# One modulated transformer block with top-k attention, spatial gating and feed-forward

A Trainium2 kernel in Tile, and a series of changes to it. Each change is traced through the code, then its result is given.

The kernel normalises 512 rows of 1024 features and projects them into attention, indexer and gated-mixing inputs. It then adds a gated residual, runs a feed-forward of width 2816 and writes the second residual after a final norm scaled by `final_norm_g`. Large products split each fp32 operand into `hi` and `lo` F32R parts and sum three matmuls in PSUM (`mm3`); the feed-forward forms its blocks by sums and differences of sub-blocks in the loop `for q in range(-2, NQ)`. Many weights and modulation rows pass through one `stream` list, whose entries `ensure` loads ahead and prepares in order. SBUF tags such as `acc`, `E6` and `hi`, and PSUM tags `b0` to `b7`, have fixed slot counts, so a new tile of a tag waits until every access of the tile whose slot it takes is done.

## The inputs

The reference program's inputs, by name, type and shape:

~~~text
x: float32 [1, 512, 1024]
c: float32 [1, 1024]
positions: int32 [1, 512]
w_ada: float32 [1, 1024, 6144]
b_ada: float32 [1, 6144]
norm1_g: float32 [1, 1024]
w_in: float32 [1, 1024, 6216]
gmlp_ln_g: float32 [1, 1024]
gmlp_ln_b: float32 [1, 1024]
gmlp_w_s: float32 [1, 8, 128, 128]
gmlp_b_s: float32 [1, 8, 128]
idx_k_ln_g: float32 [1, 64]
idx_k_ln_b: float32 [1, 64]
w_proj_a: float32 [1, 1024, 1024]
w_proj_b: float32 [1, 1024, 1024]
w_out: float32 [1, 1024, 1024]
norm2_g: float32 [1, 1024]
w_ffn_in: float32 [1, 1024, 5632]
w_ffn_out: float32 [1, 2816, 1024]
final_norm_g: float32 [1024]
~~~

## The kernel

This version passes the check below. Parts that the changes do not touch are left out, as marked.

~~~python
import math
from collections import deque
from contextlib import ExitStack
import concourse.bass as bass
import concourse.tile as tile
from concourse import mybir
from concourse._compat import with_exitstack
F32 = mybir.dt.float32
F32R = mybir.dt.float32r
I32 = mybir.dt.int32
AF = mybir.ActivationFunctionType
OP = mybir.AluOpType
AX = mybir.AxisListType
S = 512
D = 1024
DFF = 2816
EPS = 1e-6
MAGIC = 12582912.0
TWO_PI = (6.28125, 0.0019350051879882812, 3.019813448190689e-07, 1.0253131677018246e-11)
FILL = -3.0e38
TAKEN = -3.39e38
NEG = -1e30
KZ = ([0, 1, 2, 3, 4, 5, 6, 7, 12, 13, 20], [8, 9, 10, 11, 16, 17, 18, 19, 14, 15, 21])
NZ = 6
def _plan():
    def quads(*starts):
        return [(k0, 4, ((c, 256),)) for c in starts for k0 in (0, 4)]
    def pairs(*starts):
        return [(k0, 2, ((c, 512),)) for c in starts for k0 in (0, 2, 4, 6)]
# ... lines 30 to 45 left out
def block_kernel(ctx: ExitStack, tc: tile.TileContext, x, w_in,
# ... lines 47 to 49 left out
    T, V, A, P, SY = nc.tensor, nc.vector, nc.scalar, nc.gpsimd, nc.sync
    ctx.enter_context(tc.manual_schedule())
    tiny = ctx.enter_context(tc.tile_pool(name="tiny", bufs=1))
    base = ctx.enter_context(tc.tile_pool(name="base", bufs=1))
    early = ExitStack()
    epool = early.enter_context(tc.tile_pool(name="early", bufs=1, space=bass.MemoryType.PSUM))
    psum = []
    x, out = x[0], out[0]
    def packed(ap, name):
# ... lines 59 to 66 left out
    HOME = {f"S2_{k}": 192 * (1 - k % 2) for k in range(8)} | {"E2": 0, "E3": 192, "E4": 0, "E7": 192, "E1": 0}
    def at_line(pool, tag, dims, dt, name, off=0):
        n = math.prod(dims)
        pad = (256 - HOME[tag]) % 256 or 192 if tag in HOME else 0
        t = pool.tile([128, n + pad // 4], dt, name=name, tag=tag, bufs=1)
        o = (off - HOME.get(tag, 0)) % 256 // 4
        letters = "abcd"[:len(dims)]
        return t[:, o:o + n].rearrange(f"p ({' '.join(letters)}) -> p {' '.join(letters)}",
                                       **dict(zip(letters[1:], dims[1:])))
    def bank(k, name="bank"):
        return psum[0].tile([128, 512], F32, name=name, tag=f"b{k}", bufs=1)
    def f(ap):
        return ap.bitcast(F32)
    def rows_bcast(vec, n):
        return bass.AP(tensor=vec.tensor, offset=vec.offset, ap=[[0, 128], [1, n]])
    def mm3(o, wl, rl, start, stop, **kw):
        (wh, wlo), (rh, rlo) = wl, rl
        T.matmul(o, wh, rh, start=start, stop=False, **kw)
        T.matmul(o, wh, rlo, start=False, stop=False, **kw)
        T.matmul(o, wlo, rh, start=False, stop=stop, **kw)
    stream, wseq, chunk = [], [], {}
    st = dict(prep=0, limit=1 << 30)
    RAWB = 3
    mrot = [0]
    def add_w(src, kts, c0, n, lo=None, where=None):
        stream.append(dict(kind="w", src=src, kts=kts, c0=c0, n=n, lo=lo or V, where=where))
        wseq.append(len(stream) - 1)
        return len(stream) - 1
    def add_m(dma, fn, early=False, mid=True):
        stream.append(dict(kind="m", fn=fn, dma=dma, early=early, mid=not early and mid))
        return len(stream) - 1
    def issue(i):
        e = stream[i]
        if e["kind"] == "m" and e["early"]:
            k = mrot[0]
            mrot[0] += 1
            raw = s2pair(k % 8, F32).rearrange("p a n -> p (a n)")
        elif e["kind"] == "m" and e["mid"]:
            raw = mid.tile([128, 1024], F32, name="mraw", tag=e["mid"], bufs=1)
        else:
            raw = base.tile([128, 1024], F32, name="raw", tag="raw", bufs=RAWB)
        e["raw"] = raw
        if e["kind"] == "m":
            e["dma"](raw)
            return
        k0, nk, n = e["kts"][0], len(e["kts"]), e["n"]
        e["view"] = lambda t: t[:, :nk * n].rearrange("p (j n) -> p j n", j=nk)
        SY.dma_start(raw[:, :nk * n], e["src"](k0, nk, e["c0"] if isinstance(e["c0"], tuple) else ((e["c0"], n),)))
    def prep(i):
# ... lines 116 to 120 left out
        if e["where"] is None:
            hi = base.tile([128, 1024], F32R, name="hi", tag="hi", bufs=3)
            lo = base.tile([128, 1024], F32R, name="lo", tag="lo", bufs=3)
        elif isinstance(e["where"], tuple):
            hi, lo = (at_line(base, t, (1024,), F32R, "wx") for t in e["where"])
        else:
            t = at_line(ffn[0], e["where"], (2, 1024), F32R, "wx", 128 * (e["where"] == "E1"))
            hi, lo = t[:, 0], t[:, 1]
        if i == W1[0]:
            V.tensor_copy(hi[:, :m], e["raw"][:, :m])
# ... lines 131 to 137 left out
    def ensure(upto):
        upto = min(upto, len(stream) - 1, st["limit"] - 1)
        while True:
            for i in range(st["prep"], min(st["prep"] + 16, len(stream), st["limit"])):
                if "raw" in stream[i]:
                    continue
                if room(i):
                    issue(i)
                elif stream[i]["kind"] == "w" or not stream[i]["mid"]:
                    break
            if st["prep"] > upto:
                break
            prep(st["prep"])
            st["prep"] += 1
    def room(i):
        e = stream[i]
        pend = stream[st["prep"]:i]
        if e["kind"] == "m" and e["early"]:
            return sum(p["kind"] == "m" for p in pend) < 8
        if e["kind"] == "m" and e["mid"]:
            return all(p["kind"] == "w" for p in pend) and len(pend) <= 1
        return sum(p["kind"] == "w" or not (p["early"] or p["mid"]) for p in pend) < RAWB
    def get(i, ahead=2):
        k = wseq.index(i)
        ensure(wseq[min(k + ahead, len(wseq) - 1)])
        return chunk[i]
    cols = tiny.tile([128, 80], F32, name="cols")
# ... lines 165 to 169 left out
    ident = tiny.tile([128, 128], F32, name="ident")
    mid_stack = ExitStack()
    mid = mid_stack.enter_context(tc.tile_pool(name="mid", bufs=1))
    csb = base.tile([128, D], F32, name="csb", tag="csb", bufs=1)
    crow = mid.tile([128, D], F32, name="crow", tag="A0", bufs=1)[0:1]
    pack = mid.tile([128, 323], F32, name="pack", tag="A2", bufs=1)
    SY.dma_start(pack, small)
    A.dma_start(crow, c_row)
    vmid = mid_stack.enter_context(tc.tile_pool(name="vmid", bufs=1))
# ... lines 179 to 181 left out
    base.tile([128, 16], F32, name="fill")
    vmid.tile([128, 16], F32, name="fill")
    def s2pair(k, dt=F32R, name="s2"):
        return at_line(base, f"S2_{k}", (2, S), dt, f"{name}{k}")
    G1 = tiny.tile([128, 2, 8], F32, name="G1")
    Gc = tiny.tile([128, 2, 16], F32, name="Gc")
    Gg = tiny.tile([128, 2, 8], F32, name="Gg")
    gh = tiny.tile([128, 2, 8], F32R, name="gh")
    gl = tiny.tile([128, 2, 8], F32, name="gl")
    def mod_row(s, kt):
# ... lines 192 to 197 left out
        def dma(raw):
            SY.dma_start(raw, w_shsc[s * D + kt * 128:s * D + (kt + 1) * 128, :])
        def fn(raw):
            V.tensor_tensor_reduce(out=raw, in0=raw, in1=csb if s > 1 or kt else pc, scale=scale, scalar=init[:, k],
                                   op0=OP.mult, op1=OP.add, accum_out=o)
        return dma, fn
    def gate_cols(g, half):
        k = slice(4 * half, 4 * half + 4)
        V.tensor_copy(gh[:, g, k], Gg[:, g, k])
        V.tensor_sub(gl[:, g, k], Gg[:, g, k], f(gh[:, g, k]))
    def gate_diag(o, col, half):
        for j in range(4):
            A.activation(o[:, j * 128:(j + 1) * 128], ident, AF.Copy, scale=col[:, 4 * half + j:4 * half + j + 1])
    def gate_sum(g, half, dh, dl, b):
        p = bank(b, "mod")
        T.matmul(p, onesr, dh, start=True, stop=False)
        T.matmul(p, onesr, dl, start=False, stop=True)
        A.activation(gate_b[1 + g][:, half * 512:(half + 1) * 512], p, AF.Copy)
    def gate1_row(kt):
        dma, dot = mod_row(4, kt)
        def fn(raw):
            dot(raw)
            if kt % 4 == 3:
                half = kt // 4
                gate_cols(0, half)
                d = [base.tile([128, 512], F32R, name="dg", tag="acc", bufs=2) for _ in range(2)]
                gate_diag(d[0], f(gh[:, 0]), half)
                gate_diag(d[1], gl[:, 0], half)
                sec_done.append((half, tick[0] + 2, d))
        return dma, fn
    def group(src, c0, n=256, K=8, mods=None, pool=False, where=None, nm=1, mraw="A2"):
        ids = []
        for k0 in range(0, K, 4):
            ids.append(add_w(src, list(range(k0, min(K, k0 + 4))), c0, n,
                             P if pool == 2 or pool and k0 % 8 == 0 else V, where.pop(0) if where else None))
            for _ in range(nm if isinstance(nm, int) else nm[k0 // 4]):
                m = next(mods, None) if mods is not None else None
                if m is not None:
                    add_m(*m, mid=mods is mm_ and mraw)
        return ids
    W1M, W1 = [], []
    mods1 = [iter([mod_row(0, kt), mod_row(1, kt)]) for kt in range(8)]
    for c in "00w11w22w33w44w55w66w77w":
        if c == "w":
            W1.append(add_w(w_in, [len(W1)], ((3072, 256), (2048, 512)), 768, "later"))
        else:
            W1M.append(add_m(*next(mods1[int(c)]), True))
    W_Q = [group(w_in, 3584 + 256 * g) for g in range(2)]
    W_VKI = [add_w(w_in, kts, ((3328, 256), (4096, 72)), 328) for kts in ([0, 1, 2], [3, 4, 5], [6, 7])]
# ... lines 247 to 254 left out
    W_AV = [[add_w(w_in, [k0, k0 + 1], 1024 + 512 * h, 512, V if k0 % 4 else P) for k0 in range(0, 8, 2)] for h in range(2)]
    W_AU = [group(w_in, 256 * g, pool=2) for g in range(4)]
    W_GA, W_PA = [], []
# ... lines 258 to 260 left out
    W_GB = [group(w_in, 5192 + 256 * g, pool=2 * (g == 1), mods=mm_ if g else None, nm=(g > 1, 1), mraw=False)
# ... lines 262 to 265 left out
    W_PB = [group(w_pb, 256 * g, mods=mm_, nm=((0, 1), (1, 1), (1, 0), (0, 0))[g], mraw="k_hi") for g in range(4)]
    W_O = [add_w(w_o, [k0, k0 + 1], 512 * h, 512, V, where) for h, k0, where in
# ... lines 268 to 270 left out
    W_F = [group(w_ffn_in, c, where=wh) for c in (0, DFF)]
    st["limit"] = len(stream)
    dram = ctx.enter_context(tc.tile_pool(name="dram", bufs=1, space=bass.MemoryType.DRAM))
    wsum = {n: dram.tile([11 * 128, 512], F32, name=f"wsum{n}") for n in (1, 2, 3, 4)}
    W_Z = {}
    def wsum_at(n, c):
        k = 1 + (c < 5)
        return wsum[n][256 * c:256 * c + 128 * k].rearrange("(p r) n -> p (r n)", r=k)
    def add_z(key):
        W_Z[key] = []
        for c in range(NZ):
# ... lines 282 to 285 left out
            W_Z[key].append(add_w(src, [k0, k0 + 1][:1 + (c < 5)], c0, 512,
                                  where=("S2_4", "S2_5") if (key, c) == ((1, 1), NZ - 1) else None))
    for key in ((0, 0), 1, 2, (1, 0), 3, 4, (1, 1)):
        add_z(key)
    def wsum_steps():
        def step(c, *moves):
            def fn():
                for n, add, src in moves:
                    if isinstance(src, tuple):
                        src = w_ffn_out(KZ[src[0]][2 * c], 1 + (c < 5), ((512 * src[1], 512),))
                    else:
                        src = wsum_at(src, c)
                    if add:
                        P.dma_start(wsum_at(n, c), src, max_dma_last_dim=4096, accum_op=OP.add)
                    else:
                        P.dma_start(wsum_at(n, c), src, max_dma_last_dim=4096)
# ... lines 302 to 308 left out
    def wstep():
        fn = wsteps.pop(0) if wsteps else None
        if fn:
            k = 20 + sum(w is not None for w in wsteps)
            t = sm[:, k:k + 1]
            A.activation(t, cols[:, 58:59], AF.Copy)
            P.tensor_copy(t, t)
            fn()
    assert next(mm_, None) is None
    sec_done = []
    tick = [0]
    xt = []
    for i in range(4):
        t = base.tile([128, D], F32, name=f"x{i}", tag=f"X{i}", bufs=1)
        SY.dma_start(t, x[i * 128:(i + 1) * 128, :])
        xt.append(t)
    issue(W1M[0])
    issue(W1M[1])
    A.activation(ident, pack[:, 195:323], AF.Copy)
    A.activation(crow, crow, AF.Silu)
    V.tensor_copy(cols[:, 0:67], pack[:, 0:67])
    posi = pack[:, 67:195].bitcast(I32)
    sm = tiny.tile([128, 64], F32, name="sm")
    mhalf = tiny.tile([128, 8], F32, name="mhalf")
    ones = mid.tile([128, 128], F32, name="ones", tag="A3", bufs=1)
    onesr = tiny.tile([128, 128], F32R, name="onesr")
    P.memset(mhalf, -0.5)
    P.memset(ones, 1.0)
    V.tensor_copy(onesr, ones)
    def t512(name, dt=F32):
        return base.tile([128, 512], dt, name=name, tag="t512", bufs=3)
    def rstd(dst, src, n, scale):
        P.tensor_scalar(dst, src, scale, EPS, op0=OP.mult, op1=OP.add)
        P.tensor_tensor(dst, dst, mhalf[:, :n], op=OP.pow)
    def split(hi, lo, src):
        A.activation(hi, src, AF.Copy)
        V.tensor_sub(lo, src, f(hi))
    R = mid.tile([128, 6, 128], F32, name="ropes", tag="A1", bufs=1)
# ... lines 347 to 364 left out
    sn = mid.tile([128, 4, 128], F32, name="sn", tag="A2", bufs=1)
    tab = {"i": mid.tile([128, 2, S], F32, name="tab_i", tag="G2", bufs=1),
           "q": mid.tile([128, 2, S], F32, name="tab_q", tag="G3", bufs=1)}
    P.memset(tab["i"][:, 0], 1.0)
    P.memset(tab["i"][:, 1], 0.0)
    def sines():
        A.activation(sn[:, 0:3:2], nl[:, None, :].to_broadcast([128, 2, 128]), AF.Sin)
        A.activation(sn[:, 1], ang, AF.Sin, scale=-1.0)
        A.activation(sn[:, 3], ang, AF.Sin)
    def table_dma(kind, b):
        o = slice(b * 128, (b + 1) * 128)
        for h in range(2):
            if kind == "q":
                P.dma_start(tab["q"][h * 16:(h + 1) * 16, :, o], sn[b * 32:b * 32 + 16, 2 * h:2 * h + 2, :])
            else:
                for q in range(2):
                    P.dma_start(tab["i"][q * 64 + h * 8:q * 64 + h * 8 + 8, :, o],
                                sn[b * 32:b * 32 + 16:2, 2 * h:2 * h + 2, :])
    def run_chain(n):
        for _ in range(n):
            if chain:
                chain.pop(0)()
    junk = mid.tile([128, D], F32, name="junk", tag="P1", bufs=1)
    ss1 = sm[:, 0:4]
    for b_ in (bsc1, bsc2):
        V.tensor_scalar(b_, b_, 1.0, None, op0=OP.add)
    V.tensor_mul(bsc1, bsc1, n1c)
    V.tensor_mul(bsc2, bsc2, n2c)
    gate_b = {1: base.tile([128, D], F32, name="gate1b", tag="gate", bufs=1)}
    def sec_tasks(flush=False):
        tick[0] += 1
        while sec_done:
            half, t, d = sec_done[0]
            if t >= tick[0] and not flush:
                break
            sec_done.pop(0)
            gate_sum(0, half, *d, mbank[0])
    mbank = [7]
    def sw(k, dt, name):
        return base.tile([128, 4, S], dt, name=name, tag=f"SW{k}", bufs=1)
    hw = [sw(k, F32R, f"h{k}") for k in range(4)]
    hT = [(hw[kt // 4][:, kt % 4], hw[2 + kt // 4][:, kt % 4]) for kt in range(8)]
    hfs = {}
    def stage_T(kt):
        pt = bank(6, "xT") if kt else first_xT
        for i in range(4):
            if kt == 0 and i == 3:
                keep_warm(2)
            T.transpose(pt[:, i * 128:(i + 1) * 128], xt[i][:, kt * 128:(kt + 1) * 128], ident)
        return pt
    def stage_E(kt, pt):
        g, sh = G1[:, 1, kt:kt + 1], G1[:, 0, kt:kt + 1]
        A.activation(hT[kt][0], pt, AF.Identity, scale=g, bias=sh)
        hf = hfs[kt] = t512("hf")
        A.activation(hf, pt, AF.Identity, scale=g, bias=sh)
    warm = epool.tile([128, 512], F32, name="warm")
    epool.tile([128, 512], F32, name="none1")
    pc = epool.tile([128, D], F32, name="crow")
    epool.tile([128, D], F32, name="none2")
    first_xT = epool.tile([128, 512], F32, name="xT")
    def keep_warm(n):
        for _ in range(n):
            T.matmul(warm[:, :128], ident, ident, start=True, stop=True)
    for _ in range(9):
        T.matmul(warm[:, :128], ones, ones, start=True, stop=True)
    for h in range(2):
        T.matmul(pc[:, h * 512:(h + 1) * 512], ones[0:1, :], crow[:, h * 512:(h + 1) * 512], start=True, stop=True)
    keep_warm(9)
    def norm1(i):
        A.activation(junk, xt[i], AF.Square, accum_out=ss1[:, i:i + 1])
        rstd(ss1[:, i:i + 1], ss1[:, i:i + 1], 1, 1.0 / D)
    def scale_x(i, c0, c1):
        V.tensor_scalar(xt[i][:, c0:c1], xt[i][:, c0:c1], ss1[:, i:i + 1], None, op0=OP.mult)
    def act_scale(i, c):
        A.activation(xt[i][:, c], xt[i][:, c], AF.Copy, scale=ss1[:, i:i + 1])
    for i in range(4):
        norm1(i)
    run_chain(17)
    scale_x(0, 0, D)
    run_chain(2)
    scale_x(1, 0, 256)
    scale_x(2, 0, 256)
    act_scale(3, slice(0, 256))
    ensure(W1M[1])
    for h in range(2):
        A.activation(csb[:, h * 512:(h + 1) * 512], pc[:, h * 512:(h + 1) * 512], AF.Copy)
    ensure(W1[0])
    pt0 = stage_T(0)
    keep_warm(5)
    stage_E(0, pt0)
    early.close()
    psum.append(ctx.enter_context(tc.tile_pool(name="psum", bufs=1, space=bass.MemoryType.PSUM)))
    stream[W1[0]]["do"]()
    act_scale(1, slice(256, D))
    act_scale(2, slice(256, D))
    pk = [bank(4, "k0"), bank(5, "k1")]
    pq = [bank(i, f"q{i}") for i in range(4)]
    outs = pk + pq
    FIRST = [min(2 * kt + 3, 15) for kt in range(8)]
    BEHIND = [min(2 * kt + 4, 15) for kt in range(8)]
    ensure(W1M[2])
    for kt in range(8):
# ... lines 467 to 472 left out
        hh, hl = hT[kt]
        kw = dict(skip_group_check=True)
        for m in range(6):
            T.matmul(outs[m], wl[m][0], hh, start=kt == 0, stop=False, **kw)
# ... lines 477 to 487 left out
                act_scale(3, slice(256, D))
        else:
            ensure(W_Q[0][1])
        run_chain((0, 0, 0, 1, 1)[kt] if kt < 5 else 0)
        if kt == 4:
            sines()
            triu = mid.tile([128, 2, 128], F32, name="triu", tag="ql", bufs=2)[:, 0]
# ... lines 495 to 509 left out
    def rope_b(key):
        v, sh = rp[key]
        V.tensor_add(v, v, sh)
    kf = mid.tile([128, 2, S], F32, name="kf", tag="A0", bufs=1)
    qif = [mid.tile([128, 2, S], F32, name=f"qif{i}", tag=f"G{i}", bufs=1) for i in range(2)]
    qi_h = [s2pair(k, F32R, "qih") for k in (0, 1)]
    qi_l = [s2pair(k, F32R, "qil") for k in (2, 3)]
    qf = [base.tile([128, 2, S], F32, name=f"qf{g}", tag=f"X{g}", bufs=1) for g in range(4)]
# ... lines 518 to 522 left out
    def qi_a(m):
        rope_a(("qi", m), qif[m // 2][:, m % 2, 128:], "i", 128, 128)
# ... lines 525 to 534 left out
    k_hi = mid.tile([128, 2, S], F32R, name="k_hi", tag="k_hi", bufs=1)
    k_lo = mid.tile([128, 2, S], F32R, name="k_lo", tag="k_lo", bufs=1)
    k_pl = mid.tile([128, 2, 128], F32, name="k_pl")
    def k_a(h):
        rope_a(("k", h), kf[:32, h], "q", 32)
    def k_b(h):
        split(k_hi[:, h], k_lo[:, h], kf[:, h])
        A.activation(k_pl[:, h], kf[:, h, :128], AF.Copy)
    v_hi, v_lo = (vmid.tile([128, 4, 256], F32R, name=t, tag=t, bufs=1) for t in ("v_hi", "v_lo"))
    kit = mid.tile([128, 4, 64], F32, name="kit", tag="A1", bufs=1)
    kin = mid.tile([128, 4, 128], F32, name="kin", tag="A2", bufs=1)
    wi = mid.tile([128, 4, 8], F32, name="wi")
    bst = mid.tile([128, 4, 24], F32, name="bst")
    mv = tiny.tile([128, 4, 2], F32, name="mv")
# ... lines 549 to 566 left out
    ki_t = mid.tile([128, 2, S], F32R, name="ki_t", tag="A3", bufs=1)
# ... lines 568 to 570 left out
    def ki_T():
        kp.append(bank(6, "kiT"))
        for tk in range(4):
            T.transpose(kp[0][:, tk * 128:(tk + 1) * 128], kin[:, tk], ident)
    def ki_a():
        p = kp[0]
        kr.append(mid.tile([128, S], F32, name="kr", tag="A1", bufs=1))
        A.activation(kr[0], p, AF.Identity, scale=igc, bias=ibc)
        rope_a("ki", kr[0], "i", 128)
    def ki_b():
        rope_b("ki")
        split(ki_hi, ki_lo, kr[0])
    sco = [mid.tile([128, (i + 1) * 128], F32, name=f"sco{i}", tag=f"sco{i}", bufs=1) for i in range(4)]
# ... lines 584 to 607 left out
    def causal(i, fill):
        d = sco[i][:, i * 128:(i + 1) * 128]
        P.affine_select(d, d, pattern=[[-1, 128]], compare_op=OP.is_ge, fill=fill, base=0, channel_multiplier=1)
    m8s = {}
    def topk_max():
        for i in (3, 2, 1):
            m8s[i] = tiny.tile([128, 8], F32, name="m8", tag=f"m8_{i}", bufs=1)
            V.max(m8s[i], sco[i])
    def topk_replace():
        for i in (3, 2, 1):
            V.match_replace(out=sco[i], in_to_replace=m8s[i], in_values=sco[i], imm_value=TAKEN)
    def topk_end(i):
        V.tensor_scalar(sco[i], sco[i], -3.2e38, NEG, op0=OP.is_gt, op1=OP.mult)
# ... lines 621 to 623 left out
    def run_bg(us):
        while bg and us > 0:
            cost, fn = bg.popleft()
            fn()
            us -= cost
    def opt_b(ids, K, rhs, banks, evac, per_chunk=None, post=None, midway=None, step=None, ahead=2, t0=0):
        pb = [bank(b, "pb") for b in banks]
        for i in ids:
# ... lines 632 to 650 left out
            sec_tasks()
    def opt_a_mm(o, tk, hi, lo, kts, lhs, K, first=True):
        for j, kt in enumerate(kts):
            a = tuple(t[:, tk * 128:(tk + 1) * 128] for t in lhs[kt])
            mm3(o, a, (hi[:, j], lo[:, j]), kt == 0 and first, kt == K - 1, skip_group_check=True)
    GB_ = [0]
    def nbanks():
        GB_[0] ^= 1
        return (0, 1) if GB_[0] else (2, 3)
    iu = [0, 0]
    def idx_accs():
        while iu[1] < iu[0]:
            idx_acc(units[iu[1]])
            iu[1] += 1
    def idx_mms(n):
        while iu[0] < 24 and n:
            idx_mm(units[iu[0]])
            iu[0] += 1
            n -= 1
    def q_rope(m):
        rope_a(("q", m), qf[m // 2][:32, m % 2], "q", 32)
    qstep = [0, 0]
    QT = {0: [lambda: q_rope(0), lambda: k_a(0)],
# ... lines 674 to 688 left out
    def q_post():
        s = qstep[0] - 1
        if s >= 9:
            idx_mms(3)
# ... lines 693 to 702 left out
    def q_mid():
        if qstep[0] - 1 == 8:
            ki_T()
            ki_a()
            ki_b()
# ... lines 708 to 719 left out
    vg = [mid.tile([128, 2, D], F32, name=f"vg{i}", tag=f"P{i}", bufs=1) for i in range(2)]
    lng = mid.tile([128, D], F32, name="lng", tag="G0", bufs=1)
    lnb = mid.tile([128, D], F32, name="lnb", tag="G1", bufs=1)
    ws = mid.tile([128, 8, 128], F32, name="ws", tag="A0", bufs=1)
# ... lines 724 to 727 left out
    def load_bs():
        late["bsb"] = mid.tile([128, 8, 128], F32, name="bsb", tag="G3", bufs=1)
        P.dma_start(late["bsb"], bass.AP(tensor=gmlp_b_s.tensor, offset=gmlp_b_s.offset,
                                         ap=[[0, 128], [128, 8], [1, 128]]))
    def ws_mask():
        late["wmT"] = mid.tile([128, 8, 128], F32, name="wmT", tag="G2", bufs=1)
        V.tensor_tensor(late["wmT"], ws, triu[:, None, :].to_broadcast([128, 8, 128]), op=OP.mult)
    VT = {0: [lambda: q_rope(2), lambda: rope_b(("q", 1))],
# ... lines 736 to 746 left out
    mva = tiny.tile([128, 4, 2], F32, name="mva")
    rva = sm[:, 12:16]
    def ln_v(tk, h):
        V.bn_stats(bst[:, tk, h * 6:h * 6 + 6], vg[tk // 2][:, tk % 2, h * 512:(h + 1) * 512])
        if h:
            V.bn_aggr(mva[:, tk], bst[:, tk, 0:12])
# ... lines 753 to 772 left out
    def ln_v2(tk):
        v = vg[tk // 2][:, tk % 2]
        V.scalar_tensor_tensor(v, v, mva[:, tk, 0:1], lng, op0=OP.subtract, op1=OP.mult)
        V.scalar_tensor_tensor(v, v, rva[:, tk:tk + 1], lnb, op0=OP.mult, op1=OP.add)
# ... lines 777 to 795 left out
    AT = {3: [0], 4: [1, 2], 5: [3], 6: [4], 7: [5], 8: [6], 9: [7]}
    def au_post():
        for m in AT.get(austep[1], []):
            mix_mm(m)
        austep[1] += 1
# ... lines 801 to 820 left out
    def au_evac(g):
        def ev(pb):
            u = mid.tile([128, 2, S], F32, name="u", tag="A1" if g % 2 else "A0", bufs=1)
# ... lines 824 to 830 left out
    AS = {}
    SCALE = 128 ** -0.5
    def at_split(u, apart=False):
# ... lines 834 to 836 left out
        qh = mid.tile([128, 2, 128], F32R, name="qh", tag="qh", bufs=2)
        ql = mid.tile([128, 2, 128], F32R, name="ql", tag="ql", bufs=2)
# ... lines 839 to 844 left out
    part = [mid.tile([128, 4, S], F32, name=f"part{i}", tag=f"P{i}", bufs=1) for i in range(2)]
    sig = {}
    def ga_evac(g):
        def ev(pb):
            sg = sig[g] = mid.tile([128, 2, S], F32, name="sg", tag="A3", bufs=1)
            for m in range(2):
                A.activation(sg[:, m], pb[m], AF.Sigmoid)
# ... lines 852 to 855 left out
            def mul():
                for m in range(2):
                    k = 2 * g + m
                    V.tensor_mul(part[k // 4][:, k % 4], pb[m], sig[g][:, m])
# ... lines 860 to 867 left out
    gbt = [mid.tile([128, 2, S], F32, name=f"gb{g}", tag=f"G{g}", bufs=1) for g in range(4)]
# ... lines 869 to 883 left out
    def at_soft_a(u):
# ... lines 885 to 888 left out
        else:
            t = mid.tile([128, 2, S], F32, name="pt", tag=f"A{u % 3}", bufs=1)
            pt = [t[:, 0], t[:, 1]]
        mx = tiny.tile([128, 8], F32, name="mx", tag="mx", bufs=3)
# ... lines 893 to 911 left out
    def at_T(u):
        i, hp = aun[u]
        pt, _ = AS["p", u]
        th = mid.tile([128, 4, 2, 128], F32R, name="th", tag="A2", bufs=1)
        tl = mid.tile([128, 4, 2, 128], F32R, name="tl", tag="A3", bufs=1)
# ... lines 917 to 941 left out
    NU = len(aun)
# ... lines 943 to 961 left out
    GBN = [1, 2, 2, 1, 1, 1, 2, 2, 2, 2, 2, 2, 2, 2, 2, 2, 2, 2, 0]
# ... lines 963 to 988 left out
    for i in range(4):
        xt[i] = base.tile([128, D], F32, name=f"xr{i}", tag=f"X{i}", bufs=1)
# ... lines 991 to 993 left out
    OM = {"A11": 0, "S1": 1, "S2": 2, "A12": 3, "S3": 0, "S4": 1, "A22": 2}
    OW = {"B11": ("k_lo", "A3"), "T1": ("v_hi", "v_lo"), "T2": ("G0", "G1"), "T4": ("k_lo", "A3")}
    def o_issue(*which):
        for name, kh, h, tag in (("B11", 0, 0, "A1"), ("B12", 0, 1, "A0"), ("B22", 1, 1, "A2"), ("B21", 1, 0, "k_hi")):
            if name not in which:
                continue
            t = oraw[name] = mid.tile([128, 2, S], F32, name="oraw", tag=tag, bufs=1)
            SY.dma_start(t.rearrange("p j n -> p (j n)"), w_o(2 * kh, 2, ((h * 512, 512),)))
    def o_w(key, src):
        if key in OW:
            ow[key] = tuple((vmid if t[0] == "v" else mid).tile([128, 2, S], F32R, name="ow", tag=t, bufs=1)
                            for t in OW[key])
        else:
            ow[key] = tuple(base.tile([128, 2, S], F32R, name=t, tag=t, bufs=3) for t in ("hi", "lo"))
        split(*ow[key], oraw[src])
    def o_sub(o, a, b):
        V.tensor_sub(oraw[o], oraw[a], oraw[b])
    def m_block(key):
        k, th = {"A11": (0, 0), "S2": (0, 0), "S3": (0, 0), "A21": (0, 1), "S1": (0, 1), "S4": (0, 1),
                 "A12": (2, 0), "A22": (2, 1)}[key]
        return part[0][:, k:k + 2, th * 256:(th + 1) * 256]
# ... lines 1015 to 1025 left out
    def m_low(k0):
        for k in (k0, k0 + 1):
            V.tensor_sub(mT[k][1], part[1][:, k % 4], f(mT[k][0]))
# ... lines 1029 to 1044 left out
    O_STEPS = [[lambda: o_w("B11", "B11")],
# ... lines 1046 to 1063 left out
    ss2 = tiny.tile([128, 4, 5], F32, name="ss2")
# ... lines 1065 to 1075 left out
    def resid(*a):
        resid_v(*a)()
    def row_rstd(tk):
        V.tensor_reduce(r2[:, tk:tk + 1], ss2[:, tk], op=OP.add, axis=AX.X)
        P.tensor_tensor(r2[:, tk:tk + 1], r2[:, tk:tk + 1], mhalf[:, :1], op=OP.pow)
    HB = {}
    h2f = {}
    xn = {}
    def norm2_x(half):
        t = at_line(ffn[0], "E7", (2, D), F32, "xn")
        for tk in (2 * half, 2 * half + 1):
            xn[tk] = t[:, tk % 2]
            if tk % 2:
                A.activation(xn[tk], xt[tk], AF.Copy, scale=r2[:, tk:tk + 1])
            else:
                V.tensor_scalar(xn[tk], xt[tk], r2[:, tk:tk + 1], None, op0=OP.mult)
    def norm2_T(half):
        if half:
            h2w = sw(0, F32, "h2f")
        for kh in range(2):
            HB[kh, half] = [at_line(base, f"S2_{(kh * 2 + half) * 2 + e}", (4, 256), F32R, "h2", 192) for e in range(2)]
            if half == 0:
                t = ffn[0].tile([128, 4, 256], F32, name="h2f", tag=f"F{kh}", bufs=1)
# ... lines 1099 to 1102 left out
        for k2 in range(4):
# ... lines 1104 to 1115 left out
            A.activation(hi, hf, AF.Copy)
            low.append(lambda a=lo, b=hf, c=hi: V.tensor_sub(a, b, f(c)))
        return low
    NQ = 18
    sraw, sd, saw = {}, {}, []
    def s_issue(q):
        if q >= NQ:
            return
        c0 = (2 + q // 2) * 256 + (DFF if q % 2 else 0)
        sraw[q] = []
        both = at_line(ffn[0], "E2", (2, 4, 2, 128), F32, "raw") if q == -2 else None
        for kh in range(2):
            if both is not None:
                t = both[:, kh]
            elif q % 2 and kh:
                t = ffn[0].tile([128, 4, 2, 128], F32, name="raw", tag="F0" if q > 0 else "E5", bufs=1)
            else:
                t = base.tile([128, 4, 2, 128], F32, name="raw", tag="raw", bufs=RAWB)
            SY.dma_start(t.rearrange("p j a n -> p (j a n)"), w_ffn_in(4 * kh, 4, ((c0, 256),)))
            sraw[q].append(t)
    def s_pair(q, n):
        if q % 2 == 0:
            return (base.tile([128, 4, 2, 128], F32R, name="hi", tag="hi", bufs=3),
                    base.tile([128, 4, 2, 128], F32R, name="lo", tag="lo", bufs=3))
        if n < 2:
            t = at_line(ffn[0], f"E{n}", (2, 4, 2, 128), F32R, "sx", 128 * (n == 1 and q % 4 == 1))
            return t[:, 0], t[:, 1]
        return tuple(at_line(base, f"S2_{2 + e}", (4, 2, 128), F32R, "sx") for e in range(2))
    def s_prep(q):
        if q >= NQ:
# ... lines 1146 to 1148 left out
        A11, A21, A12, A22 = ra[:, :, 0], ra[:, :, 1], rb[:, :, 0], rb[:, :, 1]
        def a0():
            if q == -1:
                saw.append(sw(1, F32R, "sa"))
            d["A"] = tuple(base.tile([128, 4, 128], F32R, name="sa", tag="acc", bufs=2) if q == -2 else
                           saw[0][:, 2 * (q % 2) + e].rearrange("p (j n) -> p j n", j=4) for e in range(2))
            A.activation(d["A"][0], A11, AF.Copy)
        def d0a():
            V.tensor_add(A21, A21, A22)
        def d0b():
            V.tensor_sub(d["A"][1], A11, f(d["A"][0]))
            V.tensor_sub(A11, A21, A11)
        def a1():
            d["B"] = s_pair(q, 0)
            A.activation(d["B"][0], rb, AF.Copy)
        def d1a():
            V.tensor_sub(d["B"][1], rb, f(d["B"][0]))
        def d1b():
            V.tensor_sub(rb, rb, A11[:, :, None, :].to_broadcast([128, 4, 2, 128]))
        def a2():
            d["C"] = s_pair(q, 1)
            A.activation(d["C"][0], ra, AF.Copy)
        def d2():
            V.tensor_sub(d["C"][1], ra, f(d["C"][0]))
        def a3():
            d["D"] = s_pair(q, 2)
            A.activation(d["D"][0], rb, AF.Copy)
        def d3():
            V.tensor_sub(d["D"][1], rb, f(d["D"][0]))
        return [(a0, d0a, d0b), (a1, d1a, d1b), (a2, d2), (a3, d3)]
    def seed(Z, ZB, dst, src):
        Z[dst] = [bank(ZB[dst][e], "po") for e in range(2)]
        for e in range(2):
            A.activation(Z[dst][e], Z[src][e], AF.Copy)
    def keep(Z, src, tag):
        Z["s", src] = [t512("ps") if tag is None else base.tile([128, 512], F32, name="ps", tag=tag, bufs=2)
# ... lines 1185 to 1187 left out
    def add_kept(Z, dst, src):
        for e in range(2):
            V.tensor_add(Z[dst][e], Z[dst][e], Z["s", src][e])
    O, OB = {}, ((4, 5), (6, 7), (0, 1), (2, 3))
# ... lines 1192 to 1226 left out
    ffn.append(ctx.enter_context(tc.tile_pool(name="ffn", bufs=1)))
# ... lines 1228 to 1235 left out
    for half in range(2):
        for h in range(2):
            po = O[2 * half + h]
            def res(e, *between):
                resid(po[e], 512 * h, 512, h, 2 * half + e, gate_b[1], *between)
            for n_, i in enumerate(W_O[2 * h:2 * h + 2]):
# ... lines 1242 to 1247 left out
                if (half, h, n_) == (1, 1, 0):
                    low = norm2_T(0)
            if (half, h) == (0, 0):
                res(0)
                ensure(WF0[2])
                res(1)
                stream[WF0[2]]["do"]()
                (a0, d0a, d0b), (a1, d1a, d1b), (a2, d2), (a3, d3) = s_prep(-2)
                a0()
                a1()
            elif (half, h) == (0, 1):
                res(0)
                res(1)
                ensure(WF0[3])
                d0a()
# ... lines 1263 to 1266 left out
                a2()
            elif (half, h) == (1, 0):
                res(0)
                res(1)
                stream[WF0[3]]["do"]()
            else:
                low[0]()
                d2()
                low[1]()
                low[2]()
                res(0, low[3])
                res(1)
                row_rstd(2)
                row_rstd(3)
                norm2_x(1)
                d1a()
                d1b()
                a3()
                d3()
    gate_b[2] = base.tile([128, D], F32, name="gate2b", tag="gate", bufs=1)
    gz = {}
    gq = {}
    def gtile(m):
        if m not in gq:
            n = 4 if m < 20 else 2
            t = (sw((2, 3, 0)[m // 4], F32, "gq") if m < 12 else
                 ffn[0].tile([128, n, S], F32, name="gq", tag=("E5", "E6", "F1")[(m - 12) // 4], bufs=1))
# ... lines 1294 to 1298 left out
    def f_evac(g):
        def ev(pb):
            for m in range(2):
                fs[m] = t512("fs")
                A.activation(fs[m], pb[m], AF.Silu)
        return ev
    def fu_evac(g):
        def ev(pb):
            for m in range(2):
                V.tensor_mul(gtile(2 * g + m), fs[m], pb[m])
        return ev
    EV = (f_evac, fu_evac)
    TB = {}
    def t_diff(q, *ns):
        b11, b21, b12, b22 = (h2f["t", kh, th][q] for th in range(2) for kh in range(2))
        for n in ns:
            V.tensor_sub(*((b11, b12, b11), (b12, b22, b12), (b22, b22, b11), (b21, b21, b22))[n])
    def t_split(n):
        kh, th = ((0, 0), (1, 1), (0, 1), (1, 0))[n - 1]
        t = at_line(ffn[0], ("E2", "E4", "E3", "E7")[n - 1], (2, 4, 256), F32R, "tb", 192)
        for q in range(2):
            split(t[:, 0, 2 * q:2 * q + 2], t[:, 1, 2 * q:2 * q + 2], h2f["t", kh, th][q])
# ... lines 1321 to 1323 left out
    def last_load(k):
        if not mgr:
            t = ffn[0].tile([128, 2, 1024], F32, name="mraw", tag="E6", bufs=1)
            mgr[:] = [t[:, 0], t[:, 1]]
        mgl[k][0](mgr[k % 2])
    def last_mod(k):
        mgl[k][1](mgr[k % 2])
    gd = []
    def last_gate(half, k):
        if k == 0:
            gate_cols(1, half)
        if k < 2:
            gd.append(base.tile([128, 512], F32R, name="dg", tag="acc", bufs=2))
            gate_diag(gd[-1], gl[:, 1] if k else f(gh[:, 1]), half)
        else:
            gate_sum(1, half, *gd[-2:], 0)
    za, zl = {}, []
    ZA = {"A11": ("S2_0", "E2", "F0"), "S1": ("E4", "S2_4", "S2_6"), "S2": ("E3", "E7", "S2_7"),
          "A12": ("E0", "E1", "S2_2"), "S3": ("S2_0", "E2", "F0"), "A22": ("E4", "S2_4", "S2_6"),
          "S4": ("E3", "E7", "S2_7")}
    AT_ = {"A11": (0, 0), "A21": (0, 1), "A12": (1, 0), "A22": (1, 1), "S1": (0, 1), "S4": (0, 1), "S2": (0, 0),
# ... lines 1345 to 1352 left out
    def a_hi(key, c):
        h = (ZA[key] + (None,))[c]
        if c == 3:
            if not zl:
                zl.append(at_line(base, "S2_3", (4, 256), F32R, "zl"))
            k = 2 * (("A11", "S1", "S2", "A12", "S3", "A22", "S4").index(key) % 2)
            t = (zl[0][:, k:k + 1], zl[0][:, k + 1:k + 2])
        elif c == 2:
            t = at_line(base if h[0] == "S" else ffn[0], h, (4, 256), F32R, "za")
            t = (t[:, 0:2], t[:, 2:4])
        elif h[0] == "S":
            t = tuple(at_line(base, f"S2_{int(h[3:]) + e}", (4, 256), F32R, "za") for e in range(2))
        else:
            t = at_line(ffn[0], h, (2, 4, 256), F32R, "za")
            t = (t[:, 0], t[:, 1])
        za[key, c] = t
        A.activation(t[0], a_part(key, c), AF.Copy)
    def a_lo(key, c):
        hi, lo = za[key, c]
        V.tensor_sub(lo, a_part(key, c), f(hi))
    def a_sum(key, c):
        x_, y_ = {"S1": ("A21", "A22"), "S2": ("A11", "S1"), "S3": ("S2", "A22"), "S4": ("A12", "S2")}[key]
        V.tensor_sub(*(a_part(n, c) for n in (key, x_, y_)))
    def z_first():
        def b(k):
            return lambda: ensure(wseq[wseq.index(W_Z[0, 0][0]) + k])
# ... lines 1379 to 1412 left out
    def sprod(o, wb, hb, start):
        (wh, wl), (bh, bl) = wb, hb
        for j in range(4):
            mm3(o, (wh[:, j], wl[:, j]), (bh[:, j], bl[:, j]), start and j == 0, j == 3, skip_group_check=True)
    left = []
    for q in range(-2, NQ):
# ... lines 1419 to 1424 left out
        R = [bank(k, "R")[:, :256] for k in ((4, 1, 0, 7), (5, 2, 3, 6))[q % 2]]
        ps = [ffn[0].tile([128, 256], F32, name="ps", tag="rt", bufs=2) for _ in range(2)]
# ... lines 1427 to 1441 left out
        def out_late(m, u=u, dst=dict(enumerate([dst[0], dst[1]])), cur=cur):
            if u:
                V.tensor_mul(dst[m][:, t1], dst[m][:, t1], cur[m][:, t1])
            else:
                A.activation(dst[m][:, t1], dst[m][:, t1], AF.Silu)
        sprod(R[0], d["A"], HB[0, 0], True)
        A.activation(R[1], R[0], AF.Copy)
        for fn in pre[0]:
            fn()
        while left:
            left.pop(0)()
        sprod(R[3], S1_, TB[1], True)
        A.activation(ps[0], R[3], AF.Copy)
        if q < NQ - 1:
# ... lines 1456 to 1465 left out
        if 0 <= q <= 7:
            last_load(q)
        if not u:
            out_direct(0, R[0])
        sprod(R[2], S3_, TB[3], False)
# ... lines 1471 to 1481 left out
        left.append(lambda fn=out_direct, p=R[2]: fn(1, p))
        if 1 <= q <= 8:
            last_mod(q - 1)
        if q in (5, 6, 7, 9, 10, 11):
            last_gate(q // 9, (q - 5) % 4)
        wstep()
        if q in (9, 13, NQ - 2):
            a_sum("S1", {9: 0, 13: 2}.get(q, 1))
    assert not wsteps
    xo = []
    def scale_g(c0, n, tk):
        if not xo:
            for k in range(2):
                t = at_line(ffn[0], f"E{k + 1}", (2, D), F32, "xo")
                xo.extend((t[:, 0], t[:, 1]))
        cs_ = slice(c0, c0 + n)
        V.tensor_mul(xo[tk][:, cs_], xt[tk][:, cs_], fng[0][:, cs_])
# ... lines 1499 to 1512 left out
    Z, ZB = {}, ((4, 7), (0, 1), (2, 3), (5, 6))
    def zmm(o, ka, c, e, w, cc, start, stop):
        ah, al = za[ka, c // 2 if c < 5 else 3]
        wh, wl = w
        for j in range(1 + (c < 5)):
            k_ = 2 * (c % 2) + j if c < 5 else 0
            a = tuple(t[:, k_, e * 128:(e + 1) * 128] for t in (ah, al))
            mm3(o, a, (wh[:, j, cc], wl[:, j, cc]), start and j == 0, stop, skip_group_check=True)
    ALL = slice(0, 512)
    def zprod(k, ka, kw, start, tasks, ahead=2):
        if start:
            Z[k] = [bank(ZB[k][e], "pfo") for e in range(2)]
        for c, i in enumerate(W_Z[kw][:len(tasks)]):
            w = get(i, ahead if c == NZ - 1 else 2)
# ... lines 1527 to 1530 left out
    def z_copy(dst, src, scale=1.0):
        Z[dst] = [bank(ZB[dst][e], "pfo") for e in range(2)]
        for e in range(2):
            A.activation(Z[dst][e], Z[src][e], AF.Copy, scale=scale)
    def z_out(src, between=lambda: None):
        Z["s", src] = [t512("ps") if src == 3 else base.tile([128, 512], F32, name="ps", tag="acc", bufs=2)
# ... lines 1537 to 1541 left out
    def z_add(dst, src, op):
        for e in range(2):
            op(Z[dst][e], Z[dst][e], Z["s", src][e])
    def hi_(key, c):
        return lambda: a_hi(key, c)
    def lo_(key, c):
        return lambda: a_lo(key, c)
    def sm_(key, c):
        return lambda: a_sum(key, c)
    def outs_left():
        while left:
            left.pop(0)()
    fng = []
    def load_fng():
        fng.append(ffn[0].tile([128, D], F32, name="fng", tag="E0", bufs=1))
        P.dma_start(fng[0], rows_bcast(final_norm_g, D))
    sq = []
    def res_(tk, h, g=True):
        def fn():
            sq.append(resid_v((Z[h] if tk < 2 else Z[2 + h])[tk % 2], 512 * h, 512, h, tk, gate_b[2]))
            if g:
                scale_g(512 * h, 512, tk)
        return fn
    def sq_():
        while sq:
            sq.pop(0)()
# ... lines 1568 to 1624 left out
_INS = ["x", "w_in", "gmlp_ln_g", "gmlp_ln_b", "gmlp_w_s", "gmlp_b_s",
        "w_proj_a", "w_proj_b", "w_out", "w_ffn_in", "w_ffn_out", "final_norm_g", "small", "consts",
        "c_row", "w_shsc"]
_OUTS = [((1, 512, 1024), "float32")]
def _constants():
    import numpy as np
    return np.concatenate([np.eye(128), np.triu(np.ones((128, 128)))], axis=1).astype(np.float32)
def _freqs():
    import numpy as np
    k = np.zeros((4, 32), np.float32)
    k[:, :16] = (500000.0 ** (-np.arange(0, 32, 2) / 32)).astype(np.float32)
    return k.reshape(128, 1)
def kernel(**inputs):
# ... lines 1638 to 1660 left out
    for name in _INS:
        a = _np.ascontiguousarray(given[name])
        arrays[f"in_{name}_dram"] = a
        args.append(nc.dram_tensor(f"in_{name}_dram", a.shape, _mybir.dt.from_np(a.dtype), kind="ExternalInput").ap())
    for i, (shape, dtype) in enumerate(_OUTS):
        dt = _mybir.dt.from_np(_np.dtype(dtype))
        args.append(nc.dram_tensor(f"out_{i}_dram", shape, dt, kind="ExternalOutput").ap())
# ... lines 1668 to 1673 left out
~~~

## The check

Each version is built for the chip and then run in the instruction-level simulator with its race detector on. The run must end, and the outputs must be finite and agree with the reference within bounds. A version can fail by a data race (a PSUM bank conflict among them), a semaphore race, a deadlock, NaN or inf, wrong values, a read of memory that it has not written, or a refusal by the build. The simulator fills memory that was never written with NaN and refuses most reads of bytes that still belong to an earlier tile. Tile gives a tile its slot at its first write; tiles of one tag take their slots in the order in which the code first writes them, while other ready work may be reordered; a deadlock over slots is found when the kernel is built.

## Change 1, to the kernel above

~~~diff
--- before.py
+++ after.py
@@ -1332,9 +1332,9 @@
     def last_gate(half, k):
         if k == 0:
             gate_cols(1, half)
-        if k < 2:
+        elif k < 3:
             gd.append(base.tile([128, 512], F32R, name="dg", tag="acc", bufs=2))
-            gate_diag(gd[-1], gl[:, 1] if k else f(gh[:, 1]), half)
+            gate_diag(gd[-1], f(gh[:, 1]) if k == 1 else gl[:, 1], half)
         else:
             gate_sum(1, half, *gd[-2:], 0)
     za, zl = {}, []
@@ -1482,8 +1482,10 @@
         left.append(lambda fn=out_direct, p=R[2]: fn(1, p))
         if 1 <= q <= 8:
             last_mod(q - 1)
-        if q in (5, 6, 7, 9, 10, 11):
-            last_gate(q // 9, (q - 5) % 4)
+        if q in (5, 7, 9, 11):
+            last_gate(0, (q - 5) // 2)
+        if q in (9, 11, 13, 15):
+            last_gate(1, (q - 9) // 2)
         wstep()
         if q in (9, 13, NQ - 2):
             a_sum("S1", {9: 0, 13: 2}.get(q, 1))
~~~

The change spreads `last_gate` over four steps per half instead of three, running half 0 at q = 5, 7, 9, 11 and half 1 at q = 9, 11, 13, 15. Two things are to be checked: whether `gd[-2:]` and the two `acc` slots hold the matching half's `dg` pair at each `gate_sum`, and whether bank 0 has no pending `R[2]` reader when `gate_sum` writes it at q = 11 and 15.

`gd` grows only at k = 1 and k = 2: at q = 7 and 9 for half 0, at q = 11 and 13 for half 1. At q = 11 `last_gate(0, (q - 5) // 2)` stands before the half 1 call, so `gd` has two entries and `gd[-2:]` is half 0's pair. At q = 15 it has four, and the slice is half 1's pair. Tag `acc` has `bufs=2`; the third `dg` is first written at q = 11, behind the two matmuls that read the first pair. `gate_cols(1, 1)` at q = 9 writes columns 4 to 7 of `gh` and `gl`, while half 0's diagonals read columns 0 to 3.

Bank 0 is `R[2]` only for even q, from `(4, 1, 0, 7)`; odd q takes `(5, 2, 3, 6)`. The `R[2]` reader that q = 10 or 14 appends to `left` is popped by `while left:` in q = 11 or 15, ahead of `last_gate` in that body. The next bank 0 tiles belong to q = 12 and 16, after the copy into `gate_b[2]`. Both halves are complete before the loop ends at q = 17.

Verdict: it passes the check.

Result: the version passed the check.

## Change 2, to the kernel above

~~~diff
--- before.py
+++ after.py
@@ -439,7 +439,7 @@
         A.activation(xt[i][:, c], xt[i][:, c], AF.Copy, scale=ss1[:, i:i + 1])
     for i in range(4):
         norm1(i)
-    run_chain(17)
+    run_chain(12)
     scale_x(0, 0, D)
     run_chain(2)
     scale_x(1, 0, 256)
@@ -488,7 +488,7 @@
                 act_scale(3, slice(256, D))
         else:
             ensure(W_Q[0][1])
-        run_chain((0, 0, 0, 1, 1)[kt] if kt < 5 else 0)
+        run_chain((0, 0, 1, 2, 2)[kt] if kt < 5 else 0)
         if kt == 4:
             sines()
             triu = mid.tile([128, 2, 128], F32, name="triu", tag="ql", bufs=2)[:, 0]
@@ -1329,14 +1329,18 @@
     def last_mod(k):
         mgl[k][1](mgr[k % 2])
     gd = []
-    def last_gate(half, k):
+    def last_gate(n):
+        if n == 0:
+            gd.append(ffn[0].tile([128, 4, S], F32R, name="dg", tag="E6", bufs=1))
+        half, k = divmod(n, 3)
+        dh, dl = gd[0][:, 2 * half], gd[0][:, 2 * half + 1]
         if k == 0:
             gate_cols(1, half)
-        if k < 2:
-            gd.append(base.tile([128, 512], F32R, name="dg", tag="acc", bufs=2))
-            gate_diag(gd[-1], gl[:, 1] if k else f(gh[:, 1]), half)
+            gate_diag(dh, f(gh[:, 1]), half)
+        elif k == 1:
+            gate_diag(dl, gl[:, 1], half)
         else:
-            gate_sum(1, half, *gd[-2:], 0)
+            gate_sum(1, half, dh, dl, 3 * half)
     za, zl = {}, []
     ZA = {"A11": ("S2_0", "E2", "F0"), "S1": ("E4", "S2_4", "S2_6"), "S2": ("E3", "E7", "S2_7"),
           "A12": ("E0", "E1", "S2_2"), "S3": ("S2_0", "E2", "F0"), "A22": ("E4", "S2_4", "S2_6"),
@@ -1482,8 +1486,8 @@
         left.append(lambda fn=out_direct, p=R[2]: fn(1, p))
         if 1 <= q <= 8:
             last_mod(q - 1)
-        if q in (5, 6, 7, 9, 10, 11):
-            last_gate(q // 9, (q - 5) % 4)
+        if 9 <= q <= 14:
+            last_gate(q - 9)
         wstep()
         if q in (9, 13, NQ - 2):
             a_sum("S1", {9: 0, 13: 2}.get(q, 1))
~~~

The change redistributes `run_chain` counts around the first transposes and moves the second gate's `dg` data into one `E6` tile, with `last_gate` running at q = 9 to 14. Two things are to be checked: whether every `chain` step that `sines()` depends on is emitted before it, and whether the `dg` tile's last access precedes the first write of the `gq` tile that `gtile` places in `E6`.

Ahead of `sines()` the pops are 12, 2 and, for kt = 2, 3 and 4, 1 + 2 + 2: 19 in the printed calls, where those of the kernel above allow 21. The count bears on the values that `sines()` reads, and the length of `chain` is not printed. Pool `ffn`, which owns `E6`, is entered only later, so no `E6` slot is at stake there.

Group `2 + q // 2` gives q = 12 and 13 the feature blocks 16 and 17. `gtile` puts blocks 16 to 19 into one `gq` tile of tag `E6`, and the up half, q = 13, multiplies into it. `E6` has one slot. It holds `dg`, first written at q = 9 and last read by `gate_sum(1, half, dh, dl, 3 * half)` at the end of q = 14.

So the `gq` write waits for that `gate_sum`. Its matmul needs `bank(3, "mod")`, and the one slot of `b3` holds q = 13's `R[2]`. That tile is released after the deferred `out_direct`, popped from `left` in q = 14, which fills block 17 of the same waiting `gq`. `E6` waits on `b3` and `b3` on `E6`; neither can move.

Verdict: it deadlocks.

Result: the version deadlocked.

~~~text
DeadlockException: Deadlock detected!
Tile gq_6578 (needed by I-6664, InstTensorTensor from kernel.py::1443) is waiting for a slot of tag 'E6' of pool 'ffn' (bufs=1); all of that tag's slots are held by dg_6166.
Tile raw_6834 (needed by I-6835, InstDMACopy from kernel.py::1134) is waiting for a slot of tag 'raw' (without tag= or offset=, a tile's tag is its name) of pool 'base' (bufs=3); all of that tag's slots are held by raw_6568, raw_6701, raw_6703.
Tile ps_6709 (needed by I-6743, InstActivation from kernel.py::1458) is waiting for a slot of tag 'rt' of pool 'ffn' (bufs=2); all of that tag's slots are held by ps_6576, ps_6577.
If the tiles on a line above must be live at the same time, raise bufs= for their tag or give some of them another tag.
  line 1672, in kernel: with _tile.TileContext(nc) as tc:
~~~

## Change 3, to the kernel above

~~~diff
--- before.py
+++ after.py
@@ -439,7 +439,7 @@
         A.activation(xt[i][:, c], xt[i][:, c], AF.Copy, scale=ss1[:, i:i + 1])
     for i in range(4):
         norm1(i)
-    run_chain(17)
+    run_chain(12)
     scale_x(0, 0, D)
     run_chain(2)
     scale_x(1, 0, 256)
@@ -1329,14 +1329,18 @@
     def last_mod(k):
         mgl[k][1](mgr[k % 2])
     gd = []
-    def last_gate(half, k):
+    def last_gate(n):
+        if n == 0:
+            gd.append(ffn[0].tile([128, 4, S], F32R, name="dg", tag="E6", bufs=1))
+        half, k = divmod(n, 3)
+        dh, dl = gd[0][:, 2 * half], gd[0][:, 2 * half + 1]
         if k == 0:
             gate_cols(1, half)
-        if k < 2:
-            gd.append(base.tile([128, 512], F32R, name="dg", tag="acc", bufs=2))
-            gate_diag(gd[-1], gl[:, 1] if k else f(gh[:, 1]), half)
+            gate_diag(dh, f(gh[:, 1]), half)
+        elif k == 1:
+            gate_diag(dl, gl[:, 1], half)
         else:
-            gate_sum(1, half, *gd[-2:], 0)
+            gate_sum(1, half, dh, dl, 3 * half)
     za, zl = {}, []
     ZA = {"A11": ("S2_0", "E2", "F0"), "S1": ("E4", "S2_4", "S2_6"), "S2": ("E3", "E7", "S2_7"),
           "A12": ("E0", "E1", "S2_2"), "S3": ("S2_0", "E2", "F0"), "A22": ("E4", "S2_4", "S2_6"),
@@ -1482,8 +1486,8 @@
         left.append(lambda fn=out_direct, p=R[2]: fn(1, p))
         if 1 <= q <= 8:
             last_mod(q - 1)
-        if q in (5, 6, 7, 9, 10, 11):
-            last_gate(q // 9, (q - 5) % 4)
+        if 9 <= q <= 14:
+            last_gate(q - 9)
         wstep()
         if q in (9, 13, NQ - 2):
             a_sum("S1", {9: 0, 13: 2}.get(q, 1))
~~~

The change shortens the first `run_chain` call from 17 steps to 12 and keeps the second gate's diagonals in one `E6` tile, with `last_gate` running at q = 9 to 14. Two things are to be checked: whether the `E6` `dg` tile is fully read before `gtile` first writes its own `E6` tile, and whether the remaining `run_chain` calls emit every `chain` step that `sines()` needs beforehand.

`last_gate(q - 9)` first writes the `dg` tile at q = 9 and reads it last at q = 14, where n = 5 calls `gate_sum` with bank `3 * half` = 3. `E6` has `bufs=1`. `gtile` also places blocks 16 to 19 there as one `gq` tile, and group `2 + q // 2` is 8 for q = 12 and 13, so the up half at q = 13 multiplies into blocks 16 and 17. That write is emitted before the q = 14 `gate_sum`.

The circle has two slots. `gq` needs `E6`, held 1 of 1 by `dg` until that `gate_sum` has read `dh` and `dl`. Its matmul needs `b3`, held 1 of 1 by q = 13's `R[2]` from `(5, 2, 3, 6)`. The reader deferred through `left` to q = 14 must multiply `R[2]` into block 17, inside the `gq` that has no slot.

For the sines, the printed calls allow 12 + 2 + 1 + 1 = 16 pops ahead of `sines()`, where those of the kernel above allow 21. The length of `chain` is not printed, so whether a step is left over cannot be told here; the slot circle stops the build either way.

Verdict: it deadlocks.

Result: the version deadlocked.

~~~text
DeadlockException: Deadlock detected!
Tile gq_6575 (needed by I-6661, InstTensorTensor from kernel.py::1443) is waiting for a slot of tag 'E6' of pool 'ffn' (bufs=1); all of that tag's slots are held by dg_6163.
Tile raw_6831 (needed by I-6832, InstDMACopy from kernel.py::1134) is waiting for a slot of tag 'raw' (without tag= or offset=, a tile's tag is its name) of pool 'base' (bufs=3); all of that tag's slots are held by raw_6565, raw_6698, raw_6700.
Tile ps_6706 (needed by I-6740, InstActivation from kernel.py::1458) is waiting for a slot of tag 'rt' of pool 'ffn' (bufs=2); all of that tag's slots are held by ps_6573, ps_6574.
If the tiles on a line above must be live at the same time, raise bufs= for their tag or give some of them another tag.
  line 1672, in kernel: with _tile.TileContext(nc) as tc:
~~~
